# A change to a kernel

A Trainium2 kernel in Tile. Each change is traced through the code before it is run; then its result is given, and at the end why.

## The inputs

From the reference program:

~~~python
D_MODEL = 1024
BATCH = 1
SEQ = 512
DEPTH = 1
CHUNK = 64
Q_BLOCK = 128
POOL_WIDTH = D_MODEL // 2
POOL_WINDOWS = (2, 4, 8, 16)
N_POOL_GROUPS = len(POOL_WINDOWS)
POOL_GROUP = POOL_WIDTH // N_POOL_GROUPS
SB_HEAD_DIM = 64
SB_HEADS = (D_MODEL // 2) // SB_HEAD_DIM
SB_WIDTH = SB_HEADS * SB_HEAD_DIM
IN_WIDTH = POOL_WIDTH + 3 * SB_WIDTH
N_BRANCHES = 2
D_FF = 4 * D_MODEL
RMS_EPS = 1e-6
DEPTH_2 = 2
MIX_WIDTH = D_MODEL
MLA_HEADS = 8
MLA_NOPE_DIM = 64
MLA_ROPE_DIM = 32
MLA_V_DIM = 64
MLA_Q_LORA = 384
MLA_KV_LORA = 256
MLA_WIDTH = MLA_HEADS * MLA_V_DIM
ROPE_THETA = 10000.0
CONV_CH = MIX_WIDTH - MLA_WIDTH
CONV_GROUPS = 8
CONV_K = 31
IN_COLS = MLA_Q_LORA + MLA_KV_LORA + MLA_ROPE_DIM + 2 * CONV_CH
D_FF_2 = 2816
FFN_CONV_K = 3
EPS = 1e-6
_drawn_inputs = setup_inputs
def setup_inputs(seed=0):
    out = dict(first_inputs(seed))
    for name, value in second_inputs(seed + 1).items():
        if name != "x":
            out[name + "_2"] = value
    return out
def setup_inputs(seed=0):
    import zlib
    import numpy as np
    out = dict(_drawn_inputs(seed))
    spreads = {}
    factors = {'g_pre_mix': 2.958,
     'pool_scale': 4.649,
     'b_gate': 8.0,
     'g_post_mix': 3.762,
     'g_pre_mlp': 4.089,
     'g_post_mlp': 4.772,
     'g_mix_2': 8.0,
     'g_q_2': 8.0,
     'g_kv_2': 8.0,
     'b_dw_conv_2': 7.993,
     'g_conv_ln_2': 32.679,
     'b_conv_ln_2': 29.356,
     'g_ffn_2': 7.875,
     'b_dw_ffn_2': 8.0,
     'g_final_2': 7.784}
    for name, (base, spread) in spreads.items():
        noise = np.random.default_rng([zlib.crc32(name.encode()), seed]).standard_normal(out[name].shape)
        drawn = base * np.exp(spread * noise) if base else spread * noise
        out[name] = __import__('jax').numpy.asarray(drawn.astype(out[name].dtype))
    for name, factor in factors.items():
        out[name] = (out[name] * factor).astype(out[name].dtype)
    return out
~~~

## The kernel

This version passes the check below. Parts that the changes do not touch are left out, as marked.

~~~python
import math
from collections import deque
from itertools import zip_longest
import numpy as np
import concourse.bass as bass
import concourse.bacc as bacc
import concourse.tile as tile
from concourse import mybir
from concourse.bass_utils import run_bass_kernel_spmd
from concourse.masks import make_identity
F32 = mybir.dt.float32
FR = mybir.dt.float32r
# ... lines 13 to 16 left out
PSUM = bass.MemoryType.PSUM
P = 128
S = 512
D = 1024
KT = D // P
# ... lines 22 to 24 left out
SBH, SBD = 8, 64
# ... lines 26 to 29 left out
FIRST1 = 4
EARLY = ((0,), (1,), (2,), (3, 4))
HELD = (5,)
GATE_ORDER = (5, 0, 1, 2, 3, 4, 6, 7)
NL = 2
H2 = 8
QL, KVL, ROPE = 384, 256, 32
CONV_K = 31
# ... lines 38 to 44 stand in the diff
BANKS = (("av", 1), ("t", 2), ("mm", 1), ("mm", 1), ("s", 1), ("s", 1))
POOL_BLOCKS = 1
POOL_TAPS = 1
PACE_GLU, PACE_ROPE, PACE_RANK, PACE_HEAD = 4, 1, 2, 2
OUT_TILES = 2
OUT_POOL = (2, 5)
LAG = 5
OUTER_LAG = 1
FILL_FIRST = 8
FILL = (6, 4, 4, 5)
WHOLE = (slice(0, S),)
HALVES = (slice(0, S // 2), slice(S // 2, S))
SCALE2 = 1.0 / math.sqrt(96.0)
UNIT = 8
# ... lines 59 to 64 stand in the diff
        for i in range(0, len(blocks), UNIT):
            units.append(blocks[i : i + UNIT])
    def tiles(name, l, kts, cols):
        return [(name, l, P * k, cols) for k in kts]
    def outer(name, l, nk, colsets):
        return [(name, l, P * k, c) for k in range(nk) for c in colsets]
    k8 = range(KT)
    add(outer("w_in", None, KT, [_span(1536 + P * c) for c in range(4)]))
    for p in range(5):
        if p < 4:
            add(tiles("w_in", None, k8, _span(512 + P * p)))
            add(tiles("w_in", None, k8, _span(1024 + P * p)))
        if p > 0:
            for i in EARLY[p - 1]:
                for half in range(2):
                    add(tiles("w_gate", None, k8, _span(half * D + P * i)))
            add(tiles("w_in", None, k8, _span(P * (p - 1))))
    for i in HELD:
        for half in range(2):
            add(tiles("w_gate", None, k8, _span(half * D + P * i)))
    add([("w_pool_mix", g, 0, _span(0)) for g in range(4)])
    for i in GATE_ORDER:
        late = i not in HELD and not any(i in e for e in EARLY)
        if late:
            add(tiles("w_gate", None, k8, _span(P * i)))
        add(tiles("w_br_pool", None, range(4), _span(P * i)) + tiles("w_br_sb", None, range(4), _span(P * i)))
        if late:
            add(tiles("w_gate", None, k8, _span(D + P * i)))
    for i in range(KT):
        add(tiles("w_out", None, k8, _span(P * i)))
    for c in range(NF1 // CHUNK1):
        fs = list(range(c * CHUNK1, (c + 1) * CHUNK1))
        if c == 0:
            add(outer("w_up", None, KT, [_span(P * f) for f in fs[:FIRST1]]))
            fs = fs[FIRST1:]
        for f in fs:
            add(tiles("w_up", None, k8, _span(P * f)))
        for m in range(KT):
            add(tiles("w_down", None, range(c * CHUNK1, (c + 1) * CHUNK1), _span(P * m)))
    perm = np.concatenate([np.arange(16, 32), np.arange(16)])
    for l in range(NL):
        cr = QL + KVL
        ca, cg = cr + ROPE, cr + ROPE + 512
        add(outer("w_in_2", l, KT, [_span(ca), _span(cg), _span(ca + P), _span(cg + P)]))
        for i in range(2, GLU_EARLY):
            add(tiles("w_in_2", l, k8, _span(ca + P * i)))
            add(tiles("w_in_2", l, k8, _span(cg + P * i)))
        add(tiles("w_in_2", l, k8, np.concatenate([cr + np.arange(32)] * 2 + [cr + perm] * 2)))
        for j in range(2):
            add(tiles("w_in_2", l, k8, _span(QL + P * j)))
        for j in range(3):
            add(tiles("w_in_2", l, k8, _span(P * j)))
        for i in range(GLU_EARLY, 4):
            add(tiles("w_in_2", l, k8, _span(ca + P * i)))
            add(tiles("w_in_2", l, k8, _span(cg + P * i)))
        vcols = np.concatenate([h * P + 64 + np.arange(64) for h in range(H2)])
        add(outer("w_ukv_2", l, 2, [vcols[_span(P * c)] for c in range(4)]))
        for p in range(4):
            kc = np.concatenate([(2 * p + e) * P + np.arange(64) for e in range(2)])
            qe, qo = 2 * p * 96, (2 * p + 1) * 96
            even = np.concatenate([qe + np.arange(64), qe + 64 + np.arange(32), qe + 64 + perm])
            odd = np.concatenate([qo + 64 + np.arange(32), qo + 64 + perm, qo + np.arange(64)])
            add(
                tiles("w_ukv_2", l, range(2), kc)
                + tiles("w_uq_2", l, range(3), even)
                + tiles("w_uq_2", l, range(3), odd)
            )
        for half in range(2):
            for cols in (range(2), range(2, 4), range(4, NYB)) if half == 0 else (range(NYB),):
# ... lines 134 to 159 stand in the diff
        ("pool_scale", None, 512),
        ("b_gate", None, 2 * D),
        ("g_post_mix", None, D),
        ("g_pre_mlp", None, D),
        ("g_post_mlp", None, D),
        ("g_final_2", None, D),
    ]
    for l in range(NL):
        items += [
            ("g_mix_2", l, D),
# ... lines 170 to 175 left out
            ("g_ffn_2", l, D),
            ("w_dw_ffn_2", l, 3 * 2 * FF2),
            ("b_dw_ffn_2", l, 2 * FF2),
# ... lines 179 to 184 left out
def shape_constants():
    inv_freq = (np.float32(1.0) / (np.float32(10000.0) ** (np.arange(0, 32, 2, dtype=np.float32) / np.float32(32)))).astype(np.float32)
    freq = np.zeros(P, np.float32)
    phase = np.full(P, math.pi / 2)
    freq[64:] = np.tile(inv_freq, 4)
    phase[96:112] = math.pi
    phase[112:] = 0.0
    ph_h = np.floor(phase * 1024) / 1024
    cols = [freq, ph_h, phase - ph_h]
    for w in WINDOWS:
        for t in range(16):
            cols.append(np.full(P, w / min(t + 1, w)))
    return np.stack(cols, axis=1).astype(np.float32)
NCONST = 3 + 16 * len(WINDOWS)
def pack_vectors(inputs):
    items, _, n = vector_plan()
    cols = []
    for name, l, size in items:
        v = inputs[name] if l is None else inputs[name][l]
        if v.ndim == 2:
            k, c = v.shape
            cols.append(v.T.reshape(c // P, P, k).transpose(1, 0, 2).reshape(P, -1))
        else:
            cols.append(v.reshape(-1, P).T)
    return np.ascontiguousarray(np.concatenate(cols, axis=1))
def cody(x, bits):
# ... lines 211 to 220 stand in the diff
        self.table, self.table_users = None, []
    def setup(self, ctx):
        tc, nc = self.tc, self.nc
        self.ctx = ctx
        pool = lambda name, bufs=1, **k: ctx.enter_context(tc.tile_pool(name=name, bufs=bufs, **k))
        self.const = pool("const")
        self.wp = pool("wp", 4, reuse_waits="tile")
        self.xp = pool("xp", KT, reuse_waits="tile")
        self.rp = pool("rp", 2, reuse_waits="tile")
        c = self.const
        items, self.off, nv = vector_plan()
        self.vec = c.tile([P, nv], F32, name="vec")
        self.cst = c.tile([P, NCONST], F32, name="cst")
        self.first_gain = c.tile([P, KT], F32, name="g0")
        self.first_loads()
        self.ident = c.tile([P, P], F32, name="ident")
        make_identity(nc, self.ident)
        self.ones = c.tile([P, P], F32, name="ones")
        nc.gpsimd.memset(self.ones, 1.0)
        self.e0 = c.tile([P, 1], F32, name="e0")
        nc.gpsimd.memset(self.e0, 0.0)
        nc.gpsimd.memset(self.e0[0:1, :], 1.0)
        self.te = c.tile([P, S], F32, name="te")
# ... lines 244 to 249 stand in the diff
            nc.gpsimd.memset(t, -math.log(2.0 * n) / 3.0)
            self.lna[n] = t
    def first_loads(self):
        dma = self.nc.sync.dma_start
        dma(out=self.first_gain, in_=self.vec_d[:, 0:KT])
        self.x = []
        for i in range(KT):
            t = self.xp.tile([P, S], F32, name="x")
            dma(out=t, in_=self.xT[i * P : (i + 1) * P, :])
            self.x.append(t)
# ... lines 260 to 262 left out
        dma(out=self.vec, in_=self.vec_d)
        dma(out=self.cst, in_=self.cst_d)
    def load_x(self, eng):
        self.x = []
        for i in range(KT):
            t = self.xp.tile([P, S], F32, name="x")
            eng.dma_start(out=t, in_=self.xT[i * P : (i + 1) * P, :])
            self.x.append(t)
    def v(self, name, l, i, n=1):
        o = self.off[name, l]
        if o == 0:
            return self.first_gain[:, i : i + n]
        return self.vec[:, o + i : o + i + n]
    TABLES = {
# ... lines 277 to 279 left out
        AF.Silu: "silu_and_others",
# ... lines 281 to 285 left out
    def act(self, func, **kw):
        name = self.TABLES[func]
        if name != self.table:
            load = self.nc.scalar.preload_act_table_set(name)
            for ins in self.table_users:
                self.issue_behind(load, ins)
            self.table, self.table_users, self.table_load = name, [], load
        ins = self.nc.scalar.activation(func=func, **kw)
        self.issue_behind(ins, self.table_load)
        self.table_users.append(ins)
        return ins
    def prep(self, u, eng=None):
        nc = self.nc
        n = len(self.plan[u]) * P
# ... lines 300 to 311 stand in the diff
            self.cur += 1
            self.blk = 0
        while self.prepped < min(self.cur + 1 + ahead, len(self.plan)):
            self.prep(self.prepped)
            self.prepped += 1
        hi, lo = self.units[self.cur]
        b = self.blk
        self.blk += n
        assert self.blk <= len(self.plan[self.cur])
        return hi[:, b * P : (b + n) * P], lo[:, b * P : (b + n) * P]
    def mm3(self, ps, wb, xb, start, stop, **kw):
        mm = self.nc.tensor.matmul
        mm(ps, lhsT=wb[0], rhs=xb[0], start=start, stop=False, **kw)
        mm(ps, lhsT=wb[0], rhs=xb[1], start=False, stop=False, **kw)
        mm(ps, lhsT=wb[1], rhs=xb[0], start=False, stop=stop, **kw)
    def proj(self, pool, tag, acts, between=None, ps=None):
        if ps is None:
            ps = pool.tile([P, S], F32, name=tag)
        for k, a in enumerate(acts):
            self.mm3(ps, self.take(), a, k == 0, k == len(acts) - 1)
            if k == LAG and between is not None:
                between()
        return ps
    def proj_steps(self, pool, tag, acts, done):
        ps = pool.tile([P, S], F32, name=tag)
        for k, a in enumerate(acts):
            self.mm3(ps, self.take(), a, k == 0, k == len(acts) - 1)
            if k == len(acts) - 1:
                done(ps)
            yield
    def proj_outer(self, pool, tag, acts, n, parts=WHOLE, between=None):
# ... lines 343 to 348 stand in the diff
        assert n * len(acts) == 4 * UNIT
        w = [self.take(ahead=AHEAD if j < UNIT else 0) for j in range(n * len(acts))]
        for i, cs in enumerate(parts):
            for k, a in enumerate(acts):
                if i == 0 and k == OUTER_LAG and between is not None:
                    between()
                for j, ps in enumerate(pss):
                    self.mm3(ps[:, cs], w[k * n + j], [t[:, cs] for t in a], k == 0 and i == 0, k == len(acts) - 1, skip_group_check=True)
        return pss
    def proj_halves(self, pool, tag, acts, n, done, finish):
        w = [[self.take(ahead=AHEAD if j == 0 and k < UNIT else 2) for k in range(len(acts))] for j in range(n)]
        ready = None
        for cs in HALVES:
            for j in range(n):
                ps = pool.tile([P, S // 2], F32, name=tag)
                for k, a in enumerate(acts):
                    self.mm3(ps, w[j][k], [t[:, cs] for t in a], k == 0, k == len(acts) - 1)
                    if k == LAG and ready is not None:
                        finish(ready)
# ... lines 368 to 370 left out
    def split(self, pool, src, tags, scale=None, lo_eng=None):
        hi, lo = (pool.tile([P, S], FR, name=t) for t in tags)
        self.split_into(hi, lo, src, scale, lo_eng)
        return hi, lo
    def split_into(self, hi, lo, src, scale=None, lo_eng=None):
        nc = self.nc
        if scale is None:
            nc.scalar.copy(out=hi, in_=src)
            self.last_lo = (lo_eng or nc.vector).tensor_tensor(out=lo, in0=src, in1=hi.bitcast(F32), op=ALU.subtract)
# ... lines 380 to 382 left out
    def sq_add(self, acc, src, first, eng=None):
# ... lines 384 to 386 left out
        else:
            sq = self.rp.tile([P, S], F32, name="sq")[:, : src.shape[1]]
            nc.scalar.activation(out=sq, in_=src, func=AF.Square)
            (eng or nc.vector).tensor_tensor(out=acc, in0=acc, in1=sq, op=ALU.add)
    def square(self, src):
        sq = self.rp.tile([P, S], F32, name="sq")[:, : src.shape[1]]
        self.nc.scalar.activation(out=sq, in_=src, func=AF.Square)
        return sq
    def new_acc(self):
        return self.rp.tile([P, S], F32, name="acc", bufs=2)
    def total(self, pp, tag, acc, *more):
        full = pp.tile([P, S], F32, name=tag)
        n = acc.shape[1]
        parts = (acc,) + more
        for i, a in enumerate(parts):
            self.nc.tensor.matmul(full[:, :n], lhsT=self.ones, rhs=a, start=i == 0, stop=i == len(parts) - 1)
        return full[:, :n], full[:, n:]
    def rsqrt(self, out, src, n, dst=None):
        nc = self.nc
        a = (2.0 * n) ** (-1.0 / 3.0)
        self.act(AF.Ln, out=out, in_=src, scale=1.0 / n, bias=self.epst)
        self.act(AF.Exp, out=out, in_=out, scale=-0.5, bias=self.lna[n])
        nc.vector.scalar_tensor_tensor(out=src, in0=src, scalar=n * EPS, in1=out, op0=ALU.add, op1=ALU.mult)
        nc.vector.scalar_tensor_tensor(out=src, in0=src, scalar=-1.0, in1=out, op0=ALU.mult, op1=ALU.mult)
        nc.vector.scalar_tensor_tensor(out=out if dst is None else dst, in0=src, scalar=3.0 * n * a * a, in1=out, op0=ALU.add, op1=ALU.mult)
    def norm_in(self, pool, gname, l, on_pool=KT - 2):
        nc = self.nc
        acc = self.new_acc()
        acts = [tuple(pool.tile([P, S], FR, name=t) for t in ("xh", "xl")) for _ in range(KT)]
        def split(cs=WHOLE[0], produce=None):
            for i in range(KT):
                if produce is not None:
                    produce(i, cs)
# ... lines 420 to 429 stand in the diff
        at = {}
        def norm(pp, tag, cs, *sqs):
            tot, spare = self.total(pp, tag, acc[:, cs], *sqs)
            if scale is not None:
                V.tensor_tensor(out=tot, in0=tot, in1=scale[1][:, cs], op=ALU.mult)
            self.rsqrt(f[:, cs], tot, D, tot)
            if scale is not None:
                V.tensor_tensor(out=tot, in0=tot, in1=scale[0][:, cs], op=ALU.mult)
            at[cs.start] = tot, spare
        def residual(part):
            def add(i, cs):
                fac, spare = at[cs.start]
                V.tensor_tensor(out=spare, in0=part[i][:, cs], in1=fac, op=ALU.mult)
                V.tensor_tensor(out=self.x[i][:, cs], in0=self.x[i][:, cs], in1=spare, op=ALU.add)
            return add
        return norm, residual
    def column(self, pool, pp, tag, row):
        ps = pp.tile([P, S], F32, name=tag)
        for t in range(4):
            self.nc.tensor.matmul(ps[:, t : t + 1], lhsT=row[:, t * P : (t + 1) * P], rhs=self.e0, start=t == 0, stop=t == 3)
# ... lines 450 to 452 left out
    def block1(self):
        tc, nc = self.tc, self.nc
        mm = nc.tensor.matmul
        V, A, G = nc.vector, nc.scalar, nc.gpsimd
        cb1 = tc.tile_pool(name="cb1", bufs=1, reuse_waits="tile")
        c = cb1.__enter__()
        xg = tc.tile_pool(name="xg", bufs=KT, side="right", reuse_waits="tile")
        xgp = xg.__enter__()
        br = tc.tile_pool(name="br", bufs=4, reuse_waits="tile")
        brp = br.__enter__()
        zg_ = tc.tile_pool(name="zg", bufs=2 * sum(map(len, EARLY)) + 4, reuse_waits="tile")
        zgp = zg_.__enter__()
        at = tc.tile_pool(name="at", bufs=1, reuse_waits="tile")
        atp = at.__enter__()
        pt_ = tc.tile_pool(name="pt", bufs=3, reuse_waits="tile")
        pt = pt_.__enter__()
        pp_ = tc.tile_pool(name="pp1", bufs=1, space=PSUM, reuse_waits="tile")
        pp = pp_.__enter__()
# ... lines 471 to 473 left out
            def tile(self, shape, dt, name):
                return pp.tile(shape, dt, name=name, bufs=PB[name])
# ... lines 476 to 479 left out
        G.affine_select(out=tmp[:, P : 2 * P], in_=tmp[:, P : 2 * P], pattern=[[1, P]], compare_op=ALU.is_gt, fill=-BIG, base=0, channel_multiplier=-1)
        mask = c.tile([P, 384], FR, name="mask")
        A.copy(out=mask, in_=tmp)
        tri = self.rp.tile([P, S], F32, name="sq")[:, :P]
        G.memset(tri, -1.0)
        G.affine_select(out=tri, in_=tri, pattern=[[-1, P]], compare_op=ALU.is_ge, fill=0.0, base=0, channel_multiplier=1)
        ntri = c.tile([P, P], FR, name="ntri")
        A.copy(out=ntri, in_=tri)
        none = c.tile([P, P], FR, name="none")
        A.activation(out=none, in_=self.ones, func=AF.Identity, scale=-1.0, bias=0.0)
        identr = c.tile([P, P], FR, name="identr")
        A.copy(out=identr, in_=self.ident)
        acts, split_in, fin = self.norm_in(xgp, "g_pre_mix", None, on_pool=0)
# ... lines 493 to 515 left out
        def split_k(k, qs, res):
            V.tensor_tensor(out=k, in0=k, in1=r, op=ALU.mult)
            for e in range(2):
                me, other = slice(64 * e, 64 * e + 64), slice(64 - 64 * e, 128 - 64 * e)
                kk = atp.tile([P, S], FR, name="kk", bufs=4)
# ... lines 521 to 524 left out
        def scores(h, kk, qh, ql):
# ... lines 526 to 532 left out
            for b, n in (("zC", S), ("zB", 384), ("zA", S)):
# ... lines 534 to 539 left out
                hi = self.xp.tile([P, S], FR, name="x")[:, :n]
                lo = self.xp.tile([P, S], FR, name="x")[:, :n]
# ... lines 542 to 545 left out
        def sums(banks, sp, js):
            for j in js:
                b, c0, q0, n = where[j]
                z = banks[b]
                for part in sp[b]:
                    mm(z[:, c0 : c0 + n], lhsT=ntri, rhs=part[:, c0 : c0 + n], start=False, stop=False, skip_group_check=True)
                for j2 in range(j + 1, 4):
                    b2, c2, q2, n2 = where[j2]
                    d0 = c0 + q2 - q0
                    for i, part in enumerate(sp[b2]):
                        mm(z[:, d0 : d0 + n2], lhsT=none, rhs=part[:, c2 : c2 + n2], start=False, stop=j2 == 3 and i == 1, skip_group_check=True)
        def weigh(banks):
            at_ = {}
            for b, n in (("zA", S), ("zB", 384), ("zC", S)):
                t = pt.tile([P, S], F32, name="pt")[:, :n]
                self.act(AF.Exp, out=t, in_=banks[b][:, :n])
                hi = atp.tile([P, S], FR, name="ph" + b)[:, :n]
                lo = atp.tile([P, S], FR, name="pl" + b)[:, :n]
# ... lines 564 to 616 left out
        with tc.manual_schedule(engines={mybir.EngineType.PE}):
# ... lines 618 to 621 left out
            for t in range(4):
                vt = atp.tile([P, SBH, P], FR, name="v", bufs=4)
                src = vps[t].rearrange("p (h d) -> p h d", d=SBD)
# ... lines 625 to 648 left out
        dp_ = tc.tile_pool(name="dp", bufs=4, reuse_waits="tile")
        dp = dp_.__enter__()
        pp_ = tc.tile_pool(name="pp2", bufs=8, space=PSUM, reuse_waits="tile")
        pp = pp_.__enter__()
# ... lines 653 to 663 left out
        gt = tc.tile_pool(name="gt", bufs=KT, reuse_waits="tile")
# ... lines 665 to 689 left out
        acc = self.new_acc()
        mixg = [brp.tile([P, S], F32, name="oh" if i % 2 else "ol") for i in range(KT)]
        f = self.rp.tile([P, S], F32, name="f", bufs=1)
        def mixed(i, ps, cs=WHOLE[0], add=True):
# ... lines 694 to 704 left out
        xg = tc.tile_pool(name="xg2", bufs=KT, side="right", reuse_waits="tile")
# ... lines 706 to 709 left out
        acts, split_in, fin = self.norm_in(xgp, "g_pre_mlp", None, on_pool=KT)
# ... lines 711 to 721 left out
        ffc = tc.tile_pool(name="ffc", bufs=CHUNK1, reuse_waits="tile")
        fp = ffc.__enter__()
        ff = []
        acc = self.new_acc()
        nch = NF1 // CHUNK1
        for c in range(nch):
            a = []
            pss = up0 if c == 0 else []
# ... lines 730 to 750 left out
        V.tensor_tensor(out=q, in0=r, in1=r, op=ALU.mult)
        q2 = fp.tile([P, S], F32, name="q2", bufs=1)
        V.tensor_tensor(out=q2, in0=q, in1=q, op=ALU.mult)
        late = []
        norm, residual = self.half_norms(acc, f, (q, q2))
        def down(m, ps, cs=WHOLE[0], add=True):
            t = ff[m][:, cs]
            V.tensor_tensor(out=t, in0=t, in1=ps, op=ALU.add)
            if add:
                self.sq_add(acc[:, cs], t, m == 0, G)
            else:
                late.append(self.square(t))
            A.activation(out=t, in_=t, func=AF.Identity, scale=self.v("g_post_mlp", None, m), bias=0.0)
# ... lines 764 to 778 left out
    def _close(self, cm):
        cm.__exit__(None, None, None)
    def rope_tables(self, behind):
        tc, nc = self.tc, self.nc
        V, A, G = nc.vector, nc.scalar, nc.gpsimd
        te, tk = self.te, self.tk
        two_pi = 2.0 * math.pi
        c1 = cody(two_pi, 9)
# ... lines 787 to 791 left out
        hi, lo = te, tk
# ... lines 793 to 798 left out
        self.issue_behind(V.tensor_copy(out=a, in_=pi), behind)
        V.tensor_scalar(out=a, in0=a, scalar1=fr, scalar2=None, op0=ALU.mult)
        first = True
        for b in (20, 10):
# ... lines 803 to 806 left out
            if first:
                V.tensor_scalar(out=hi, in0=d, scalar1=mh, scalar2=ph, op0=ALU.mult, op1=ALU.add)
                V.tensor_scalar(out=lo, in0=d, scalar1=m - mh, scalar2=pl, op0=ALU.mult, op1=ALU.add)
                first = False
# ... lines 811 to 816 left out
        V.tensor_tensor(out=lo, in0=lo, in1=a, op=ALU.add)
        V.tensor_tensor(out=a, in0=hi, in1=lo, op=ALU.add)
# ... lines 819 to 822 left out
        V.tensor_tensor(out=hi, in0=hi, in1=lo, op=ALU.add)
        V.tensor_scalar(out=hi, in0=hi, scalar1=3.1415925, scalar2=-3.1415925, op0=ALU.min, op1=ALU.max)
        self.act(AF.Sin, out=a, in_=hi)
        V.tensor_scalar(out=te, in0=a, scalar1=SCALE2, scalar2=None, op0=ALU.mult)
# ... lines 827 to 829 left out
    def layer2(self, l, carry=None):
        tc, nc = self.tc, self.nc
        mm = nc.tensor.matmul
        V, A, G = nc.vector, nc.scalar, nc.gpsimd
        xg = tc.tile_pool(name="xg", bufs=KT, side="right", reuse_waits="tile")
        xgp = xg.__enter__()
        acts, split_in, fin = self.norm_in(xgp, "g_mix_2", l, on_pool=KT if l == 0 else KT - 2)
        cvp_ = tc.tile_pool(name="cvp", bufs=1, space=PSUM, reuse_waits="tile")
        cvp = cvp_.__enter__()
        pa_ = tc.tile_pool(name="ppa", bufs=7, space=PSUM, reuse_waits="tile")
        pp = pa_.__enter__()
        if carry is None:
            split_in()
            pss = self.proj_outer(pp, "b", acts, 4)
        else:
# ... lines 845 to 849 left out
            pss = self.proj_outer(pp, "b", acts, 4, HALVES, second_half)
            after()
        lp_ = tc.tile_pool(name="lp", bufs=1, reuse_waits="tile")
# ... lines 853 to 871 left out
        V.tensor_tensor(out=pk, in0=pk, in1=self.tk, op=ALU.mult)
        V.tensor_tensor(out=pk, in0=pk, in1=r, op=ALU.mult)
# ... lines 874 to 884 left out
        A.activation(out=r2, in_=r, func=AF.Square)
        def low_rank(n, gname, tag, between=None):
            out = []
            acc = self.new_acc()
            part = pp.tile([P, S], F32, name="b")
# ... lines 890 to 898 left out
        def low_rank_scale(acc, n, dst=None):
            tot, _ = self.total(pp, "b", acc)
# ... lines 901 to 903 left out
            dst = tot if dst is None else dst
# ... lines 905 to 913 left out
        for i in range(GLU_EARLY, 4):
            pa, pg = (pp.tile([P, S], F32, name="b") for _ in range(2))
# ... lines 916 to 932 left out
        for i, (name, n) in enumerate(BANKS):
            banks.append(tc.tile_pool(name=f"p{name}{i}", bufs=n, space=PSUM, reuse_waits="tile"))
# ... lines 935 to 939 left out
            def tile(self, shape, dt, name):
                return bank(name)
# ... lines 942 to 951 left out
        for t in range(4):
                vt = lp.tile([P, H2, P], FR, name="v", bufs=4)
                src = vps[t].rearrange("p (h d) -> p h d", d=64)
# ... lines 955 to 957 left out
        yp_ = tc.tile_pool(name="yp", bufs=NCV, side="right", reuse_waits="tile")
# ... lines 959 to 1014 left out
        def start(pool, tag, i):
            acc = pool.tile([P, S], F32, name=tag)
# ... lines 1017 to 1049 left out
        p3 = lp.tile([P, S], F32, name="cacc3")
# ... lines 1051 to 1053 left out
        V.tensor_tensor(out=us[3], in0=p3, in1=v3, op=ALU.add)
        us[0] = p0
        mu, _ = self.total(cvp, "cv", us[1], us[2], us[0], us[3])
        sqs = []
        for i in range(NCV):
            V.scalar_tensor_tensor(out=us[i], in0=mu, scalar=-1.0 / 512, in1=us[i], op0=ALU.mult, op1=ALU.add)
            sq = lp.tile([P, S], F32, name="pd", bufs=4)
            A.activation(out=sq, in_=us[i], func=AF.Square)
            sqs.append(sq)
        rs, _ = self.total(cvp, "cv", *sqs)
        self.rsqrt(self.rp.tile([P, S], F32, name="f", bufs=1), rs, 512, rs)
        y_part(slice(4, NYB))
        uacts = []
        for i in range(NCV):
            V.tensor_tensor(out=us[i], in0=us[i], in1=rs, op=ALU.mult)
            self.act(AF.Silu, out=us[i], in_=us[i], scale=self.v("g_conv_ln_2", l, i), bias=self.v("b_conv_ln_2", l, i))
            uacts.append(self.split(yp, us[i], ("uh", "ul")))
        for k in range(4):
            for ps in ypss:
                self.mm3(ps, self.take(), uacts[k], False, k == 3)
        for i in range(KT):
            ps = ypss[i] if i < NYB else self.proj(pmm, "mm", yacts + uacts)
            V.tensor_tensor(out=self.x[i], in0=self.x[i], in1=ps, op=ALU.add)
        self._close(yp_)
        self._close(lp_)
        for b in reversed(banks):
            self._close(b)
        self._close(cvp_)
        pp_ = tc.tile_pool(name="ppd", bufs=8, space=PSUM, reuse_waits="tile")
        pp = pp_.__enter__()
        xg = tc.tile_pool(name="xg2", bufs=KT, reuse_waits="tile")
# ... lines 1085 to 1122 stand in the diff
        acc = self.new_acc()
        r = self.rp.tile([P, S], F32, name="f", bufs=1)
        late = []
        def gain(i, cs, add=True):
            x = self.x[i][:, cs]
            if add:
                self.sq_add(acc[:, cs], x, i == 0)
            else:
                late.append(self.square(x))
            A.activation(out=x, in_=x, func=AF.Identity, scale=self.v("g_final_2", None, i), bias=0.0)
        def half(j, ps, cs):
            i = KT - 2 + j
            V.tensor_tensor(out=self.x[i][:, cs], in0=self.x[i][:, cs], in1=ps, op=ALU.add)
            gain(i, cs, cs.start == 0 or j == 0)
        def norm(cs):
            self.rsqrt(r[:, cs], self.total(pp, "b", acc[:, cs], *late)[0], D)
            late.clear()
            for j in range(0, KT, OUT_TILES):
                o = op.tile([P, OUT_TILES, S // 2], F32, name="o")
                for i in range(OUT_TILES):
                    (G if j + i in OUT_POOL else V).tensor_tensor(out=o[:, i, :], in0=self.x[j + i][:, cs], in1=r[:, cs], op=ALU.mult)
                dst = self.outT[j * P : (j + OUT_TILES) * P, cs].rearrange("(i p) s -> p i s", p=P)
                (nc.sync if j // OUT_TILES % 2 else nc.scalar).dma_start(out=dst, in_=o)
        for i in range(KT - 2):
            gain(i, WHOLE[0])
# ... lines 1148 to 1158 stand in the diff
            carry = None
def arrays(inputs):
    inputs = {n: np.asarray(a) for n, a in inputs.items()}
# ... lines 1162 to 1167 stand in the diff
    }
def kernel(**inputs):
    arr = arrays(inputs)
    nc = bacc.Bacc("TRN2", target_bir_lowering=False, num_devices=1, dynamic_dma_scratch_size=4096)
    args = [nc.dram_tensor(n, a.shape, mybir.dt.from_np(a.dtype), kind="ExternalInput").ap() for n, a in arr.items()]
    args.append(nc.dram_tensor("outT", (D, S), F32, kind="ExternalOutput").ap())
    with tile.TileContext(nc) as tc:
        program(tc, *args)
    res = run_bass_kernel_spmd(nc, [arr], core_ids=[0])
    return np.ascontiguousarray(res.results[0]["outT"].T)[None]
~~~

## The check

Each version is built for the chip and then run in the instruction-level simulator with its race detector on. The run must end, and the outputs must be finite and agree with the reference within bounds. A version can fail by a data race, a semaphore race, a deadlock, NaN or inf, wrong values, a read of memory that it has not written, or a refusal by the build. The simulator fills memory that was never written with NaN and refuses most reads of bytes that still belong to an earlier tile. Tile gives a tile its slot at its first write; tiles of one tag take their slots in the order in which the code first writes them, while other ready work may be reordered; a deadlock over slots is found when the kernel is built.

## Change 1, to the kernel above

~~~diff
--- before.py
+++ after.py
@@ -38,7 +38,13 @@
 NCV = 4
 FF2 = 2816
 NF2 = FF2 // P
-CHUNK2 = 11
+CHUNKS2 = (0, 8, 15, 22)
+PLAIN2 = 3
+NDOWN = 3
+SUM_PAIRS = 4
+SUMS = ("S1", "S2", "S3", "S4")
+QUARTERS = ("a11", "a12", "a21", "a22")
+SIDE_FROM, SIDE_STEP = 24, 4
 GLU_EARLY = 3
 NYB = 7
 YBANKS = ("s", "s", "t", "t", "av")
@@ -59,6 +65,8 @@
 AHEAD = 3
 def _span(c0, n=P):
     return np.arange(c0, c0 + n)
+def chunks2():
+    return [range(a, b) for a, b in zip(CHUNKS2, CHUNKS2[1:])]
 def weight_plan():
     units = []
     def add(blocks):
@@ -134,26 +142,41 @@
                 add([("w_o_2", l, P * (4 * half + k), _span(P * i)) for k in range(4) for i in cols])
         for i in range(NYB, KT):
             add(tiles("w_o_2", l, k8, _span(P * i)))
-        for c in range(NF2 // CHUNK2):
-            fs = list(range(c * CHUNK2, (c + 1) * CHUNK2))
-            if c == 0:
-                add(outer("w_up_2", l, KT, [_span(P * f + o) for f in fs[:2] for o in (0, FF2)]))
-                fs = fs[2:]
-            for f in fs:
-                add(tiles("w_up_2", l, k8, _span(P * f)))
-                add(tiles("w_up_2", l, k8, _span(FF2 + P * f)))
-            add([("w_down_2", l, P * k, _span(P * m)) for m in range(KT) for k in range(c * CHUNK2, (c + 1) * CHUNK2)])
+        ffn = [("w_up_2", l, P * k, _span(P * f + o)) for k in range(KT) for f in range(PLAIN2) for o in (0, FF2)]
+        for ks in chunks2():
+            quarter = lambda which, f: [(which, l, f, kk) for kk in range(KT // 2)]
+            before = None
+            for f in ks:
+                if f >= PLAIN2:
+                    ffn += quarter("a11", f) + quarter("a12", f)
+                    if before is not None:
+                        ffn += quarter("a22", before)
+                    ffn += quarter("S2", f) + quarter("S1", f)
+                    if before is not None:
+                        ffn += quarter("S4", before)
+                    ffn += quarter("S3", f)
+                    before = f
+            down = [("w_down_2", l, P * k, _span(P * m)) for k in ks for m in range(NDOWN)]
+            ffn += down[:4] + quarter("a22", before) + down[4:8] + quarter("S4", before) + down[8:]
+            ffn += [("w_down_2", l, P * k, _span(P * m)) for m in range(NDOWN, KT) for k in ks]
+        add(ffn)
     return units
 def pack_weights(inputs, plan):
     out = np.zeros((len(plan), P, UNIT * P), np.float32)
     for u, blocks in enumerate(plan):
         for b, (name, l, r0, cols) in enumerate(blocks):
+            if name in QUARTERS + SUMS:
+                continue
             w = inputs[name] if l is None else inputs[name][l]
             c0 = int(cols[0])
             src = w[r0 : r0 + P]
             src = src[:, c0 : c0 + P] if np.array_equal(cols, np.arange(c0, c0 + P)) else src[:, cols]
             out[u, :, b * P : (b + 1) * P] = src
     return out
+def pack_quarters(inputs):
+    w = inputs["w_up_2"].reshape(NL, 2, KT // 2, P, 2, NF2, P)[:, :, :, :, :, PLAIN2:]
+    w = w.transpose(0, 4, 1, 5, 3, 2, 6)
+    return np.ascontiguousarray(w).reshape(NL, 4, NF2 - PLAIN2, P, KT // 2 * P)
 def vector_plan():
     items = [
         ("g_pre_mix", None, D),
@@ -211,10 +234,12 @@
     s = 2.0**bits
     return math.floor(x * s) / s
 class Kern:
-    def __init__(self, tc, xT, w, vec, cst, pos, outT):
+    def __init__(self, tc, xT, w, wq, vec, cst, pos, outT):
         self.tc, self.nc = tc, tc.nc
         self.xT, self.w, self.vec_d, self.cst_d, self.pos_d, self.outT = xT, w, vec, cst, pos, outT
+        self.wq = wq
         self.plan = weight_plan()
+        self.side = deque()
         self.units = {}
         self.prepped = 0
         self.cur, self.blk = 0, 0
@@ -244,6 +269,11 @@
         self.tk = c.tile([P, S], F32, name="tk")
         self.epst = c.tile([P, 1], F32, name="epst")
         nc.gpsimd.memset(self.epst, EPS)
+        self.wneg = {}
+        for l in range(NL):
+            t = c.tile([P, 3 * NF2], F32, name=f"wneg{l}")
+            nc.gpsimd.tensor_scalar(out=t, in0=self.v("w_dw_ffn_2", l, 3 * NF2, 3 * NF2), scalar1=-1.0, scalar2=None, op0=ALU.mult)
+            self.wneg[l] = t
         self.lna = {}
         for n in (D, 512, QL, KVL):
             t = c.tile([P, 1], F32, name=f"lna{n}")
@@ -300,12 +330,64 @@
         raw = self.wp.tile([P, UNIT * P], F32, name="raw", bufs=3)
         hi = self.wp.tile([P, UNIT * P], FR, name="whi")
         lo = self.wp.tile([P, UNIT * P], FR, name="wlo")
-        cuts = (0, n) if eng is None else (0, n // 2, n)
-        for cs in map(slice, cuts, cuts[1:]):
-            nc.sync.dma_start(out=raw[:, cs], in_=self.w[u, :, cs])
+        if eng is None and any(b[0] in QUARTERS + SUMS for b in self.plan[u]):
+            for c0, c1, src in self.sources(u):
+                nc.sync.dma_start(out=raw[:, c0:c1], in_=src)
+            cuts = ((0, n),)
+        else:
+            cuts = ((0, n),) if eng is None else ((0, n // 2), (n // 2, n))
+            for c0, c1 in cuts:
+                nc.sync.dma_start(out=raw[:, c0:c1], in_=self.w[u, :, c0:c1])
+        for cs in (slice(*c) for c in cuts):
             nc.scalar.copy(out=hi[:, cs], in_=raw[:, cs])
             (eng or nc.gpsimd).tensor_tensor(out=lo[:, cs], in0=raw[:, cs], in1=hi[:, cs].bitcast(F32), op=ALU.subtract)
         self.units[u] = (hi, lo)
+        if u >= SIDE_FROM and u % SIDE_STEP == 0 and self.side:
+            self.side.popleft()()
+    def sources(self, u):
+        out = []
+        for b, (name, l, f, kk) in enumerate(self.plan[u]):
+            if name in QUARTERS:
+                src = self.wq[l, QUARTERS.index(name), f - PLAIN2]
+            elif name in SUMS:
+                reg, i = divmod(f - PLAIN2, SUM_PAIRS)
+                src = self.sum_of[l, name, reg].rearrange("r (x c) -> (r x) c", c=KT // 2 * P)[i * P : (i + 1) * P]
+            else:
+                src = None
+            key = (name, f) if src is not None else None
+            if out and out[-1][0] == key:
+                out[-1][2] = b + 1
+            else:
+                out.append([key, b, b + 1, src, kk])
+        res = []
+        for key, b0, b1, src, k0 in out:
+            if key is None:
+                res.append((b0 * P, b1 * P, self.w[u, :, b0 * P : b1 * P]))
+            else:
+                res.append((b0 * P, b1 * P, src[:, k0 * P : (k0 + b1 - b0) * P]))
+        return res
+    def sums(self, ctx):
+        nc = self.nc
+        pool = ctx.enter_context(self.tc.tile_pool(name="sums", bufs=1, space=bass.MemoryType.DRAM))
+        self.sum_of = {}
+        row = 2048
+        n = NF2 - PLAIN2
+        for l in range(NL):
+            regs = [(i, min(i + SUM_PAIRS, n)) for i in range(0, n, SUM_PAIRS)]
+            quarter = lambda name, r: self.wq[l, QUARTERS.index(name), r[0] : r[1]].rearrange("a p c -> (a p c)").rearrange("(r c) -> r c", c=row)
+            def copy(dst, src):
+                return lambda: nc.scalar.dma_start(out=dst, in_=src)
+            def add(dst, src):
+                return lambda: nc.gpsimd.dma_start(out=dst, in_=src, accum_op=ALU.add, max_dma_last_dim=row)
+            for g, r in enumerate(regs):
+                for name in SUMS:
+                    self.sum_of[l, name, g] = pool.tile([(r[1] - r[0]) * P * KT // 2 * P // row, row], F32, name=f"{name}_{l}_{g}")
+            for first, more in ((("S1", "a21"), "a22"), (("S3", "a11"), "a21"), (("S2", "S1"), "a11"), (("S4", "S2"), "a12")):
+                name, base = first
+                for g, r in enumerate(regs):
+                    self.side.append(copy(self.sum_of[l, name, g], self.sum_of[l, base, g] if base in SUMS else quarter(base, r)))
+                for g, r in enumerate(regs):
+                    self.side.append(add(self.sum_of[l, name, g], quarter(more, r)))
     def take(self, n=1, ahead=AHEAD):
         if self.blk == len(self.plan[self.cur]):
             self.units.pop(self.cur, None)
@@ -343,6 +425,8 @@
         pss = [pool.tile([P, S], F32, name=tag) for _ in range(n)]
         if len(parts) == 1:
             for k, a in enumerate(acts):
+                if k == OUTER_LAG + 1 and between is not None:
+                    between()
                 for ps in pss:
                     self.mm3(ps, self.take(), a, k == 0, k == len(acts) - 1)
             return pss
@@ -420,10 +504,15 @@
                 x, (hi, lo) = self.x[i][:, cs], acts[i]
                 self.split_into(hi[:, cs], lo[:, cs], x, scale=self.v(gname, l, i))
                 self.sq_add(acc[:, cs], x, i == 0, nc.gpsimd if i < on_pool else nc.vector)
-        def finish(pp, tag):
+        def finish(pp, tag, both=False):
             r = self.rp.tile([P, S], F32, name="r", bufs=1)
-            self.rsqrt(r, self.total(pp, tag, acc)[0], D)
-            return r
+            tot = self.total(pp, tag, acc)[0]
+            if not both:
+                self.rsqrt(r, tot, D)
+                return r
+            self.rsqrt(r, tot, D, tot)
+            nc.scalar.copy(out=r, in_=tot)
+            return r, tot
         return acts, split, finish
     def half_norms(self, acc, f, scale=None):
         V = self.nc.vector
@@ -1085,38 +1174,132 @@
         xgp = xg.__enter__()
         acts, split_in, fin = self.norm_in(xgp, "g_ffn_2", l)
         split_in()
-        ffc = tc.tile_pool(name="ffc", bufs=CHUNK2, reuse_waits="tile")
+        op_ = tc.tile_pool(name="quarters", bufs=1, side="right", reuse_waits="tile")
+        ops = self.quarter_tiles(op_.__enter__())
+        hp_ = tc.tile_pool(name="hp", bufs=1, reuse_waits="tile")
+        hp = hp_.__enter__()
+        rs = []
+        def norms():
+            rs.append(fin(pp, "b", True))
+            self.quarter_inputs(hp, ops, "g_ffn_2", l, rs[0][1])
+        pss = self.proj_outer(pp, "b", acts, 2 * PLAIN2, between=norms)
+        r = rs[0][0]
+        self._close(hp_)
+        self._close(xg)
+        ffc = tc.tile_pool(name="ffc", bufs=max(len(ks) for ks in chunks2()), reuse_waits="tile")
         fp = ffc.__enter__()
-        def conv3(ps, f, tag):
-            V.tensor_tensor(out=ps, in0=ps, in1=r, op=ALU.mult)
-            w3 = self.v("w_dw_ffn_2", l, 3 * f, 3)
+        def conv3(ps, w3, f, tag):
             c = fp.tile([P, S], F32, name=tag, bufs=2)
             A.activation(out=c, in_=ps, func=AF.Identity, scale=w3[:, 1:2], bias=self.v("b_dw_ffn_2", l, f))
             V.scalar_tensor_tensor(out=c[:, 1:], in0=ps[:, : S - 1], scalar=w3[:, 0:1], in1=c[:, 1:], op0=ALU.mult, op1=ALU.add)
             V.scalar_tensor_tensor(out=c[:, : S - 1], in0=ps[:, 1:], scalar=w3[:, 2:3], in1=c[:, : S - 1], op0=ALU.mult, op1=ALU.add)
             return c
-        for c in range(NF2 // CHUNK2):
-            a = []
-            pss = []
-            if c == 0:
-                pss = self.proj_outer(pp, "b", acts, 4)
-                r = fin(pp, "b")
-            for f in range(c * CHUNK2, (c + 1) * CHUNK2):
-                pg, pv = pss[2 * f : 2 * f + 2] if 2 * f < len(pss) else (self.proj(pp, "b", acts), self.proj(pp, "b", acts))
-                cg = conv3(pg, f, "cg")
-                cv = conv3(pv, NF2 + f, "cv")
-                self.act(AF.Silu, out=cg, in_=cg)
-                V.tensor_tensor(out=cg, in0=cg, in1=cv, op=ALU.mult)
-                a.append(self.split(fp, cg, ("ah", "al")))
-            tail = 2 if l == NL - 1 and c == NF2 // CHUNK2 - 1 else 0
-            for m in range(KT - tail):
-                ps = self.proj(pp, "b", a)
-                V.tensor_tensor(out=self.x[m], in0=self.x[m], in1=ps, op=ALU.add)
-            if tail:
-                self.final(pp, a)
+        def unit(f, pg, pv, wv):
+            cg = conv3(pg, self.v("w_dw_ffn_2", l, 3 * f, 3), f, "cg")
+            cv = conv3(pv, wv, NF2 + f, "cv")
+            self.act(AF.Silu, out=pg, in_=cg)
+            V.tensor_tensor(out=pg, in0=pg, in1=cv, op=ALU.mult)
+            return self.split(fp, pg, ("ah", "al"))
+        L, R = HALVES
+        last_chunk = len(chunks2()) - 1
+        with tc.manual_schedule(engines={mybir.EngineType.PE}):
+            for c, ks in enumerate(chunks2()):
+                a = []
+                for f in ks:
+                    if f >= PLAIN2:
+                        break
+                    pg, pv = pss[2 * f : 2 * f + 2]
+                    for ps in (pg, pv):
+                        V.tensor_tensor(out=ps, in0=ps, in1=r, op=ALU.mult)
+                    a.append(unit(f, pg, pv, self.v("w_dw_ffn_2", l, 3 * (NF2 + f), 3)))
+                def snap(ps):
+                    t = fp.tile([P, S // 2], F32, name="snap", bufs=4)
+                    A.copy(out=t, in_=ps)
+                    return t
+                def times(ps, name, start, stop):
+                    hi, lo = ops[name]
+                    for kk in range(KT // 2):
+                        self.mm3(ps, self.take(), (hi[:, kk], lo[:, kk]), start and kk == 0, stop and kk == KT // 2 - 1, skip_group_check=True)
+                def p4(g):
+                    times(g["v"][:, L], "T4", False, True)
+                    V.tensor_tensor(out=g["v"][:, R], in0=g["g"][:, R], in1=g["u3"], op=ALU.add)
+                def p3(g):
+                    times(g["g"][:, R], "B22", False, True)
+                    V.tensor_tensor(out=g["g"][:, R], in0=g["g"][:, R], in1=g["u2"], op=ALU.add)
+                    a.append(unit(g["f"], g["g"], g["v"], self.wneg[l][:, 3 * g["f"] : 3 * g["f"] + 3]))
+                old = None
+                for f in ks:
+                    if f < PLAIN2:
+                        continue
+                    g = {"f": f, "v": pp.tile([P, S], F32, name="b"), "g": pp.tile([P, S], F32, name="b")}
+                    times(g["v"][:, L], "B11", True, False)
+                    u1 = snap(g["v"][:, L])
+                    times(g["g"][:, L], "B21", True, True)
+                    V.tensor_tensor(out=g["g"][:, L], in0=g["g"][:, L], in1=u1, op=ALU.add)
+                    if old is not None:
+                        p4(old)
+                    times(g["v"][:, L], "T2", False, False)
+                    g["u2"] = snap(g["v"][:, L])
+                    times(g["g"][:, R], "T1", False, False)
+                    if old is not None:
+                        p3(old)
+                    times(g["v"][:, L], "T3", False, False)
+                    g["u3"] = snap(g["v"][:, L])
+                    old = g
+                ds = [pp.tile([P, S], F32, name="b") for _ in range(NDOWN)]
+                def down(n0, n1):
+                    for n in range(n0, n1):
+                        k, m = divmod(n, NDOWN)
+                        self.mm3(ds[m], self.take(), a[k], k == 0, k == len(ks) - 1)
+                down(0, 4)
+                p4(old)
+                down(4, 8)
+                p3(old)
+                down(8, NDOWN * len(ks))
+                tail = 2 if l == NL - 1 and c == last_chunk else 0
+                for m in range(KT - tail):
+                    ps = ds[m] if m < NDOWN else self.proj(pp, "b", a)
+                    V.tensor_tensor(out=self.x[m], in0=self.x[m], in1=ps, op=ALU.add)
+                if tail:
+                    self.final(pp, a)
         self._close(ffc)
-        self._close(xg)
+        self._close(op_)
         self._close(pp_)
+    def quarter_tiles(self, pool):
+        names = ("B11", "B21", "T2", "T1", "T3", "T4", "B22")
+        return {n: tuple(pool.tile([P, KT // 2, S // 2], FR, name=n + part) for part in "hl") for n in names}
+    def quarter_inputs(self, pool, ops, gname, l, r):
+        nc = self.nc
+        V, A, G = nc.vector, nc.scalar, nc.gpsimd
+        L, R = HALVES
+        for k in range(0, KT // 2, 2):
+            h = []
+            for k0 in (k, KT // 2 + k):
+                t = pool.tile([P, 2, S], F32, name=f"h{len(h)}")
+                for j in range(2):
+                    V.scalar_tensor_tensor(out=t[:, j], in0=self.x[k0 + j], scalar=self.v(gname, l, k0 + j), in1=r, op0=ALU.mult, op1=ALU.mult)
+                h.append(t)
+            (b11, b12), (b21, b22) = ((t[:, :, L], t[:, :, R]) for t in h)
+            def put(name, src, eng):
+                hi, lo = (t[:, k : k + 2] for t in ops[name])
+                A.copy(out=hi, in_=src)
+                eng.tensor_tensor(out=lo, in0=src, in1=hi.bitcast(F32), op=ALU.subtract)
+            def temp():
+                return pool.tile([P, 2, S // 2], F32, name="t", bufs=3)
+            put("B11", b11, G)
+            put("B21", b21, G)
+            t1 = temp()
+            V.tensor_tensor(out=t1, in0=b11, in1=b12, op=ALU.subtract)
+            t2 = temp()
+            V.scalar_tensor_tensor(out=t2, in0=t1, scalar=-1.0, in1=b22, op0=ALU.mult, op1=ALU.subtract)
+            put("T2", t2, V)
+            put("T1", t1, V)
+            t3 = temp()
+            V.tensor_tensor(out=t3, in0=b22, in1=b12, op=ALU.subtract)
+            put("T3", t3, V)
+            V.scalar_tensor_tensor(out=t2, in0=t2, scalar=-1.0, in1=b21, op0=ALU.mult, op1=ALU.subtract)
+            put("T4", t2, V)
+            put("B22", b22, G)
     def final(self, pp, a):
         nc = self.nc
         V, A, G = nc.vector, nc.scalar, nc.gpsimd
@@ -1148,11 +1331,12 @@
         with self.tc.tile_pool(name="op", bufs=2 * KT // OUT_TILES) as op:
             self.proj_halves(pp, "b", a, 2, half, norm)
             norm(HALVES[1])
-def program(tc, xT, w, vec, cst, pos, outT):
+def program(tc, xT, w, wq, vec, cst, pos, outT):
     from contextlib import ExitStack
     with ExitStack() as ctx:
-        k = Kern(tc, xT, w, vec, cst, pos, outT)
+        k = Kern(tc, xT, w, wq, vec, cst, pos, outT)
         k.setup(ctx)
+        k.sums(ctx)
         carry = k.block1()
         for l in range(NL):
             k.layer2(l, carry)
@@ -1162,6 +1346,7 @@
     return {
         "xT": np.ascontiguousarray(inputs["x"][0].T),
         "w": pack_weights(inputs, weight_plan()),
+        "wq": pack_quarters(inputs),
         "vec": pack_vectors(inputs),
         "cst": shape_constants(),
         "pos": np.ascontiguousarray(inputs["positions_2"]),
~~~

### Trace

1. Hunks, in order.
- Constants: `CHUNK2` goes; `CHUNKS2`, `PLAIN2 = 3`, `NDOWN = 3`, `SUM_PAIRS = 4`, `SIDE_FROM, SIDE_STEP = 24, 4` and the names of quarters and sums come.
- `weight_plan`: the second feed-forward becomes one `add(ffn)` per layer. `pack_weights` skips quarters, and `pack_quarters` builds `wq`.
- `__init__`: `wq` and the queue `side`. `setup`: `wneg`.
- `prep`: piecewise DMA through `sources`, and one `side` entry popped on some units. `sums` fills `side` with DRAM copies and accumulating DMAs.
- `proj_outer`: `between` in the one-part form. `finish`: the `both` form.
- `layer2`: seven-product form with PSUM tag "b", tags B11 to B22, `snap`, `hp`. `program` and `arrays` pass `wq`.

2. Is the algebra right? `pack_quarters` orders (gate/value, K half), so a11, a12 are gate and a21, a22 value. With the value rows negated, Winograd needs S1 = a21+a22, S2 = S1+a11, S3 = a11+a21, S4 = S2+a12, up to signs moved to the T operands. `sums` makes exactly those. t1 = b11−b12; t2 = −t1−b22; t3 = b22−b12; T4 = −t2−b21. Then C11 = a11·b11 + a12·b21. C21 negated is v[L] after S2, S3 and a22. C22 takes g[R] + u3 before S4 is added, because `p4` precedes `p3`. Value rows come out negated, and `wneg[l][:, 3*f : 3*f+3]` restores the sign without touching the bias. The algebra holds, provided the sums are complete.

3. Does g[R] start cleanly? `times(g["g"][:, R], "T1", False, False)` has no start flag. The tile is one 2 KiB bank, and `times(g["g"][:, L], "B21", True, True)` was issued before it on the same engine, under `manual_schedule` of PE. The Trainium skill's PSUM page says a first matmul clears the bits of the whole bank, so the first T1 matmul overwrites. The Vector addition of u1 leaves the bits alone. Closed. Vector operations here have one PSUM input each: g[R] with `u3` and `u2` in SBUF, `tot` with x in SBUF. Pool reads only SBUF (`put` of b11, b21, b22).

4. Does the take order equal the plan? For f=3: a11, a12, S2, S1, S3. For f=4: a11, a12, a22(3), S2, S1, S4(3), S3. The loop takes B11, B21, p4, T2, T1, p3, T3, the same. At the chunk end: 4 down blocks, a22, 4, S4, the rest; then m=3 to 7 over k. That matches `down(0,4)`, `p4`, `down(4,8)`, `p3`. Blocks per layer: 48 + 19·28 + 22·8 = 756, hence 95 units with 4 blocks in the last. `final` holds 14 blocks, 742 to 755, in units 92 to 94: three of four slots.

5. Shapes of the sums: a region of 4 has 4·128·8//2·128//2048 = 128 rows of 2048; the last, of 3, has 96. Viewed with c=512 it has 512 rows, and pair i takes rows 128i to 128i+127. Correct.

6. PSUM slots: six "b" tiles plus the total make 7 of 8. In steady state two tiles for f and two for `old`; then three `ds`. Nothing needs more than eight at once. SBUF with `hp` open is about 32 (xh, xl) + 56 (quarters) + 14 (hp) + 44 (wp) + 16 (x) KiB plus small tiles, under the limit with room.

7. Who writes `sum_of` before `prep` reads it? The only printed writer is `self.side.popleft()()`, one entry when `u >= SIDE_FROM and u % SIDE_STEP == 0`. Per layer there are 5 regions and 4 sums, each with 5 copies then 5 additions: 40 entries, 80 in all. Pop k occurs at u = 24 + 4(k−1).

8. Units ahead of the feed-forward. Block 1: outer 4; pairs loop 8 + 10 + 4 = 22 (26); held 2 (28); pool mix 1 (29); gate order 8 + 4 (41); `w_out` 8 (49); `w_up` 32 (81); `w_down` 256 blocks. `CHUNK1` is on a left-out line: a multiple of 8 gives 32 units (113), and 4 would give 64 (145). `FIRST1 = 4` rules out less.
Layer attention: 4 + 2 + 1 + 2 + 3 + 2 + 1 + 4, then `w_o_2` 1 + 1 + 2 + 4 + 1, which is 28.
With 113, layer 0's feed-forward starts at 141 and ends at 235; layer 1's starts at 236 + 28 = 264.

9. Layer 0: S1 is entries 1–10, S3 11–20, S2 21–30, S4 31–40. S4 region 0 is copied at pop 31, u=144, and added at pop 36, u=164. S4(3) sits at blocks 48 + 20 + 20 = 88 to 91, unit 11, u=152. It is read as a copy of S2, without a12. That is already a wrong weight.

10. Layer 1: entries 41–80. S2 is 61–70: region 0 copied at u=264 and added at pop 66, u=284. S2(3) is at block 56, unit 7, u=271, so it is read unadded. S4 region 0 is copied at pop 71, u=304. S4(3) is needed at u = 264 + 11 = 275, so `sources` points the DMA at a DRAM tile to which no instruction traced so far has written. Tile orders accesses as traced, so the later copy cannot come before this read.

11. Could `CHUNK1 = 4` rescue it? All starts move by 32: layer 1 starts at 296, S4(3) is read at 307, the copy is at 304 and the addition at 324. The value would be written but incomplete. Layer 0 would then be right: the read is at 184 and the last pop at 180. A chunk of 4 would leave the first chunk's `fs` empty after `fs[FIRST1:]`, so 8 or more is the likelier reading. No printed line drains `side` before the feed-forward.

12. Remaining places: `wneg` reads `vec` after `first_loads` has traced its load. Pools close in stack order: `hp`, `xg`, then `ffc`, `op_`, `pp_`. The accumulating DMA issues from Pool, which the DMA page requires. None of these adds a fault.

13. Weighing: the pace of one entry per four units is too slow on every schedule. The layer-0 sum is short of a12, a silent error visible only at the end. The layer-1 S4 tile is read before its first write, which the check refuses at the access, or at the build. The forecast is a read of memory never written; plain wrong values come next, should a smaller chunk shift the counts.

Verdict before the run: it reads memory that it has not written, or goes out of bounds (chance of passing: 4 in 100).

### Result

The version produced NaN or inf.

~~~text
NonfiniteError: S4_1_0_161 has 65536 nan elements, 100%
~~~

## Trying a fix

Step 10 found it: `S4_1_0` is layer 1, region 0, copied only at u=304 but read at 275. The 65536 elements at 100% are one pair's whole 128 × 512 view; 161 is likely a name suffix. Step 9's missing additions share the cause, `SIDE_STEP = 4`.

~~~diff
--- before.py
+++ after.py
@@ -45,5 +45,5 @@
 SUMS = ("S1", "S2", "S3", "S4")
 QUARTERS = ("a11", "a12", "a21", "a22")
-SIDE_FROM, SIDE_STEP = 24, 4
+SIDE_FROM, SIDE_STEP = 24, 3
 GLU_EARLY = 3
 NYB = 7
~~~

Pop k now falls at u = 24 + 3(k−1). Layer 0's 40 entries end at 141, before its first sum is read at 148. Layer 1's end at 261, before 271. A chunk of 4 would only delay the reads. No tile is added, so space totals stay. Risks are closer side DMAs and a numerical fault at the output that the NaN hid; the algebra recounts correctly, so passing is likely. Chance of passing: 88 in 100.

The patched version passed the check.

The run confirms that one entry per three units completes the sums in time, with values within bounds; the patched version was not run on a chip. It cures the fault for both layers and takes back nothing of the change but the wider spacing of the side DMAs. The unit counts rest on the left-out `CHUNK1`, and no printed line checks that a sum is complete before `sources` hands it out, so a changed plan could bring the fault back.

## Why change 1 failed

The code decides the case: a read traced before its producer takes no dependency on it. Before the change the printed feed-forward weights came packed in the input `w`, written before the kernel began, so the pace of `prep` could not matter.

The result on a chip would be wrong too: by the code's order it would multiply whatever bytes that DRAM held, and layer 0's first S4 reads would lack a12.

The trace in hindsight. The forecast found the right fault but not the outcome that the check reported. Step 10 decided it; steps 7 and 8 supplied the pace and the unit count, which recount correctly.

Step 13 and the verdict name the wrong outcome: they expected a refused read of memory never written, at the access or at the build; the version built, and the check reported NaN elements.

Step 8 rested on the left-out `CHUNK1`. The result settles step 11's doubt: with a start at 296, the copy at 304 would precede the read at 307, and that tile would not be wholly NaN.

Step 9's missing a12 in layer 0 is not shown by the failing run; the patched version does not have it, since layer 0's last entry is issued at unit 141, before the read at 152.

To carry over. When precomputed operands are produced by work released on a counter of another stream, compute the counter value of each entry's release and of its first consumer, for every layer, and require the complete sum to be issued first.
